# A change to a kernel

A Trainium2 kernel in raw Bass. Each change is traced through the code before it is run; then its result is given, and at the end why.

## The inputs

From the reference program:

~~~python
D_MODEL = 1024
BATCH = 1
SEQ = 256
DEPTH = 1
D_MIX = D_MODEL
ATTN_WIDTH = D_MIX // 2
N_DIFF_HEADS = 4
DIFF_HEAD_DIM = ATTN_WIDTH // (2 * N_DIFF_HEADS)
DIFF_V_DIM = 2 * DIFF_HEAD_DIM
ATTN_QK = N_DIFF_HEADS * 2 * DIFF_HEAD_DIM
POOL_WIDTH = D_MIX - ATTN_WIDTH
POOL_WINDOWS = (2, 4, 8, 16)
N_POOL_GROUPS = len(POOL_WINDOWS)
POOL_GROUP_DIM = POOL_WIDTH // N_POOL_GROUPS
D_IN_PROJ = 2 * ATTN_QK + ATTN_WIDTH + POOL_WIDTH
ROPE_THETA = 500000.0
ROPE_DIM = DIFF_HEAD_DIM // 4
Q_BLOCK = 128
N_EXPERTS = 32
TOP_K = 4
D_EXPERT = D_MODEL
SWIGLU_LIMIT = 7.0
SWIGLU_ALPHA = 1.702
MOE_BLOCK = 128
PLE_DIM = 256
EPS = 1e-6
N_Q_HEADS = 8
N_KV_HEADS = 2
GROUP = N_Q_HEADS // N_KV_HEADS
HEAD_DIM = 64
ROT_DIM = HEAD_DIM // 4
WINDOW = 128
ATTN_BLOCK = 128
ATTN_WIDTH_2 = N_Q_HEADS * HEAD_DIM
KV_WIDTH = N_KV_HEADS * HEAD_DIM
HGRN_HEADS = 4
HGRN_KEY_DIM = 128
HGRN_VAL_DIM = 128
HGRN_KEY_WIDTH = HGRN_HEADS * HGRN_KEY_DIM
HGRN_WIDTH = HGRN_HEADS * HGRN_VAL_DIM
def setup_inputs(seed=0):
    out = dict(first_inputs(seed))
    for name, value in second_inputs(seed + 1).items():
        if name != "x":
            out[name + "_2"] = value
    return out
def setup_inputs(seed=0):
    import zlib
    import numpy as np
    out = dict(_drawn_inputs(seed))
    spreads = {}
    factors = {'lam_k2': 5.372,
     'b_gate': 3.732,
     'b_up': 8.0,
     'b_down': 6.212,
     'ple_gate_norm': 6.747,
     'ple_post_norm': 5.24,
     'norm1_w_2': 4.134,
     'q_norm_w_2': 8.0,
     'k_norm_w_2': 7.299,
     'attn_sinks_2': 200.0,
     'hgrn_lower_bounds_2': 2.836,
     'hgrn_norm_w_2': 20.326,
     'b_router_group_2': 64.0,
     'b_router_expert_2': 64.0,
     'norm2_w_2': 8.0,
     'w_router_group_2': 3.638,
     'w_router_expert_2': 3.527,
     'w_gate_experts_2': 3.305,
     'w_up_experts_2': 3.115,
     'w_down_experts_2': 3.111}
    for name, (base, spread) in spreads.items():
        noise = np.random.default_rng([zlib.crc32(name.encode()), seed]).standard_normal(out[name].shape)
        drawn = base * np.exp(spread * noise) if base else spread * noise
        out[name] = __import__('jax').numpy.asarray(drawn.astype(out[name].dtype))
    for name, factor in factors.items():
        out[name] = (out[name] * factor).astype(out[name].dtype)
    return out
~~~

## The kernel

This version passes the check below. Parts that the changes do not touch are left out, as marked.

~~~python
import math
from contextlib import ExitStack
import numpy as np
import concourse.bass as bass
from concourse import mybir
from concourse.bass import ds
F32 = mybir.dt.float32
I32 = mybir.dt.int32
BF16 = mybir.dt.bfloat16
ALU = mybir.AluOpType
ACT = mybir.ActivationFunctionType
X = mybir.AxisListType.X
P = 128
T = 256
TT = T // P
D = 1024
DC = D // P
EPS = 1e-6
NEG = -1.0e30
E = 32
# ... lines 21 to 24 left out
SLOTS = 6
SLOT = 4096
ROPE_THETA = 500000.0
ROT = 16
# ... lines 29 to 36 stand in the diff
    sems = {}
    def sem(name):
        if name not in sems:
            sems[name] = ctx.enter_context(nc.semaphore(name))
        return sems[name]
    def sb(name, shape, dt=F32):
        return ctx.enter_context(nc.sbuf_tensor(name, shape, dt))
    with ctx:
        ring = sb("ring", [P, SLOTS, SLOT])
        h = sb("h", [P, TT, D])
        xs = sb("xs", [P, TT, D])
        xT = sb("xT", [P, DC, T])
        Z = sb("Z", [P, TT, 4864])
        scr = sb("scr", [P, 9216])
        ps = ctx.enter_context(nc.psum_tensor("ps", [P, 8, 512], F32))
        ident = sb("ident", [P, P])
        zeros = sb("zeros", [P, P])
        ones = sb("ones", [P, P])
# ... lines 55 to 58 left out
        iota = sb("iota", [P, CAP])
        sel = sb("sel", [P, E + 1])
# ... lines 61 to 67 stand in the diff
        posf = sb("posf", [P, 2 * TT])
        ang = sb("ang", [P, 4, 8])
# ... lines 70 to 78 left out
        lbc = sb("lbc", [P, 2, 4])
        lb = sb("lb", [P, 3, 4])
# ... lines 81 to 83 left out
        def bank(k):
            return ps[:, k, :]
        ss, ms, rt, rstd = (st[:, 2 * k:2 * k + 2] for k in range(4))
        qss, qms, qrt, qrs = (st[:, 8 + 32 * k:40 + 32 * k] for k in range(4))
# ... lines 88 to 98 left out
        post = Z[:, 1, 3840:4864]
        bias_gu = Z[:, 0, 0:512]
        bias_dn = Z[0:E, 0, 2048:3072]
        act_g, act_t, act_h = (Z[:, 0, 3072 + 512 * k:3584 + 512 * k] for k in range(3))
        moe = Z[:, 1, :]
        wrt = moe[:, 0:256].rearrange("p (c e) -> p c e", c=DC)
        wrt2 = scr[:, 5120:5632].rearrange("p (c e) -> p c e", c=DC)
# ... lines 106 to 112 stand in the diff
        rank = moe[:, 616:1128].rearrange("p (a r) -> p a r", a=TT)
# ... lines 114 to 122 left out
        gates_T = moe[0:E, 3496:3496 + T]
        rows = (scr[:, 1024:1536], moe[:, 3432:3688])
        def cols(name, lo, n):
            src = w[name][0].rearrange("(p c) n -> p c n", p=P)
            return src[:, :, lo:lo + n], src.shape[1], n
        PARTS = (K, Q, U, V)
        PART_LO = {Q: 0, K: 512, V: 1024, U: 1536}
        front = [cols("w_in", PART_LO[part], 512) for part in PARTS]
        front += [(w["w_out"][0].rearrange("(c p) n -> p c n", p=P)[:, :, 512 * k:512 * (k + 1)], DC, 512) for k in range(2)]
# ... lines 132 to 143 stand in the diff
        FF = (1024, 512)
# ... lines 145 to 150 left out
        NR = (32, 36)
# ... lines 152 to 193 left out
        def middle_full(i):
            s = i % SLOTS
# ... lines 196 to 203 stand in the diff
        sA1 = scr[:, 2304:4352].rearrange("p (g k) -> p g k", k=T)
        pT2 = scr[:, 4352:7424].rearrange("p (g q) -> p g q", q=P)
        ao = scr[:, 8192:9216].rearrange("p (a n) -> p a n", a=TT)
        hq, fg = Z[:, 0, 3840:4864], Z[:, 1, 3840:4864]
# ... lines 208 to 224 left out
        def _(sp):
            for a in range(TT):
                sp.dma_start(h[:, a, :], w["x"][0, a * P:(a + 1) * P, :]).then_inc(sem(f"x_loaded{a}"), 16)
            sp.dma_start(gcol[:, A_NORM, :], w["attn_norm"][0].rearrange("(p c) -> p c", p=P)).then_inc(sem("gain_loaded"), 16)
            for s, (src, c, n) in enumerate(front):
                sp.dma_start(slot(s, c, n), src).then_inc(full[s], 16)
            n_late = [0]
            def late(dst, src):
# ... lines 233 to 241 stand in the diff
            late(brt[:, :], w["b_router"][0].partition_broadcast(P))
            late(brt2[:, 0:4], w["b_router_group_2"][0].partition_broadcast(P))
# ... lines 244 to 273 left out
            experts(0, lambda s: sp.wait_ge(sem("proj"), 2 * s + 2) if s < 4 else sp.wait_ge(sem("out1"), 2 * s - 6))
            for i, ((src, c, n), _) in enumerate(middle):
                s = i % SLOTS
                if i < SLOTS:
                    sp.wait_ge(free[s], E)
                else:
                    sp.wait_ge(sem("dense2"), middle[i - SLOTS][1])
                sp.dma_start(slot(s, c, n), src).then_inc(full[s], 16)
# ... lines 282 to 288 stand in the diff
        def _(pool):
            done = [0]
            def step(ins):
                ins.then_inc(sem("pool_chain"), 1)
                done[0] += 1
                pool.wait_ge(sem("pool_chain"), done[0])
# ... lines 295 to 299 left out
                               pattern=[[-1, P]], channel_multiplier=1).then_inc(sem("ident"), 1)
# ... lines 301 to 330 left out
            pool.wait_ge(sem("ident"), 1)
# ... lines 332 to 339 left out
            for dst, src in ((wrt, w["w_router"][0].rearrange("(c p) e -> p c e", p=P)),
# ... lines 341 to 343 left out
                             (bias_gu[3 * E:4 * E, :], w["b_up"][0][:, 512:1024]),
# ... lines 345 to 350 stand in the diff
                v = pair[:, level, :].rearrange("p (b j) -> p b j", j=n)
# ... lines 352 to 360 left out
        def _(act):
            def load(dst, src, name="small_loaded"):
                act.dma_start(dst, src, allow_slow_non_contiguous=src.shape[-1] * src.ap[-1][0] != src.shape[-1]).then_inc(sem(name), 16)
# ... lines 364 to 370 stand in the diff
            norm(A_NORM, lambda a: act.wait_ge(sem(f"x_loaded{a}"), 16))
            for k, name in enumerate(("positions", "positions_2")):
# ... lines 373 to 385 left out
            def leave_z(j):
                part, a = PARTS[j // 2], j % 2
                act.wait_ge(sem("proj"), j + 1)
                act.wait_ge(sem("rstd"), 1)
# ... lines 390 to 392 left out
                lo = PART_LO[part]
# ... lines 394 to 396 left out
            act.wait_ge(sem("mean_sq"), QK_NTH[0])
            act.activation(qrt[:, 16:32], qms[:, 16:32], ACT.Sqrt).then_inc(sem("root"), 1)
# ... lines 399 to 402 left out
            act.wait_ge(sem("mean_sq"), QK_NTH[1])
            act.activation(qrt[:, 0:16], qms[:, 0:16], ACT.Sqrt).then_inc(sem("root"), 1)
# ... lines 405 to 431 left out
            act.wait_ge(sem("mean_sq"), SUB_NTH)
            act.activation(qrt[:, 0:8], qms[:, 0:8], ACT.Sqrt).then_inc(sem("root"), 1)
            act.wait_ge(sem("mix_turned"), TT + 2)
            act.copy(xT[:, 0:4, P:2 * P], bank(7).rearrange("p (g t) -> p g t", g=4)).then_inc(sem("mix_copied_act"), 1)
            def experts(k, ready):
# ... lines 437 to 439 left out
                if k == 1:
                    act.wait_ge(sem("group_max"), 1)
                    for a in range(TT):
                        act.activation(few[:, 100 + 4 * a:104 + 4 * a], logit[:, a, 0:4], ACT.Exp, bias=few[:, 8 + a:9 + a],
                                       accum_out=few[:, 12 + a:13 + a]).then_inc(sem("group_exp"), 1)
# ... lines 445 to 461 left out
                def leave_hid(q, p):
                    after(act, k, q, "pe", "hid", p)
                    lo, n = ((T, T), (0, P))[k]
                    act.copy(hid[:, lo:lo + n], bank(7)[:, T:T + n]).then_inc(done_by(q, "act", "hid"), 1)
                def leave_y(q, p, n, s0):
                    stage(act, k, q, n, s0, "down")
                    act.copy(y[:, 0:(512, 256)[k]], bank((7, 5)[k])[:, 0:(512, 256)[k]]).then_inc(done_by(q, "act", "y"), 1)
                def leave_rows(q, p):
                    after(act, k, q, "pe", "gathered", p)
                    act.copy(rows[k], bank(6)[:, 0:(512, 256)[k]]).then_inc(done_by(q, "act", "rows"), 1)
# ... lines 472 to 483 stand in the diff
                        leave_rows(q, p + 1)
# ... lines 485 to 496 left out
                with act.If(n > 0):
                    with act.Fori(0, n) as p:
# ... lines 499 to 501 left out
                        leave_back(q, p)
# ... lines 503 to 554 stand in the diff
                act.wait_ge(sem("row_max"), 3 + a)
                for g in range(8):
                    act.activation(sc[:, g, :], sc[:, g, :], ACT.Exp, bias=qss[:, 8 * a + g:8 * a + g + 1],
                                   accum_out=qms[:, 8 * a + g:8 * a + g + 1]).then_inc(sem("probs"), 1)
            act.activation(qrt[:, 0:16], qrt[:, 0:16], ACT.Exp).then_inc(sem("sink_exp"), 1)
# ... lines 560 to 567 left out
            act.wait_ge(sem("mean_sq"), HG_NTH)
            act.activation(qrt[:, 0:8], qms[:, 0:8], ACT.Sqrt).then_inc(sem("root"), 1)
# ... lines 570 to 575 left out
        def _(dve):
            done = [0]
            def step(ins):
                ins.then_inc(sem("dve_chain"), 1)
                done[0] += 1
                dve.wait_ge(sem("dve_chain"), done[0])
            tt, ts, stt = dve.tensor_tensor, dve.tensor_scalar, dve.scalar_tensor_tensor
            def norm(k):
                dve.wait_ge(sem("norm_sumsq"), 2 * (k + 1))
                ts(ms, ss, 1.0 / D, EPS, ALU.mult, ALU.add).then_inc(sem("mean_sq"), 1)
                dve.wait_ge(sem("root"), NORM_NTH[k])
                step(dve.reciprocal(rstd, rt))
                for a in range(TT):
                    ts(xs[:, a, :], h[:, a, :], rstd[:, a:a + 1], None, ALU.mult).then_inc(sem("norm_xs"), 1)
                for b in range(4):
                    a, half = b // 2, b % 2
                    dve.wait_ge(sem("norm_turned"), 4 * k + b + 1)
                    tt(xT[:, 4 * half:4 * half + 4, a * P:(a + 1) * P], bank(b).rearrange("p (c t) -> p c t", c=4),
                       gcol[:, k, 4 * half:4 * half + 4, None].broadcast_to([P, 4, P]), ALU.mult)\
                        .then_inc(sem("norm_xT"), 1)
# ... lines 596 to 598 left out
                ts(qms[:, 0:ngroup], qss[:, 0:ngroup], 1.0 / width, EPS, ALU.mult, ALU.add).then_inc(sem("mean_sq"), 1)
                dve.wait_ge(sem("root"), nth)
# ... lines 601 to 615 left out
                dve.wait_ge(sem("norm_turned"), b + 1)
                tt(xT[:, 4 * half:4 * half + 4, a * P:(a + 1) * P], bank(4 + b).rearrange("p (c t) -> p c t", c=4),
                   gcol[:, A_NORM, 4 * half:4 * half + 4, None].broadcast_to([P, 4, P]), ALU.mult)\
                    .then_inc(sem("norm_xT"), 1)
            dve.wait_ge(sem("norm_sumsq"), 2)
            ts(ms, ss, 1.0 / D, EPS, ALU.mult, ALU.add).then_inc(sem("mean_sq"), 1)
            dve.wait_ge(sem("root"), NORM_NTH[A_NORM])
            dve.reciprocal(rstd, rt).then_inc(sem("rstd"), 1)
# ... lines 624 to 650 left out
                ts(means_qk[:, part], sums_qk[:, part], 1.0 / 64, EPS, ALU.mult, ALU.add).then_inc(sem("mean_sq"), 1)
                dve.wait_ge(sem("root"), nth)
# ... lines 653 to 705 left out
            for a in range(TT):
                tt(xs[:, a, 0:512].rearrange("p (g d) -> p g d", d=P), o[:, 4 * a:4 * a + 4, :],
                   subln[:, None, :].broadcast_to([P, 4, P]), ALU.mult).then_inc(sem("mix_ready"), 1)
            dve.wait_ge(sem("mix_turned"), TT + 1)
            dve.tensor_copy(xT[:, 0:4, 0:P], bank(6).rearrange("p (g t) -> p g t", g=4)).then_inc(sem("mix_copied_dve"), 1)
            dve.wait_ge(sem("late_loaded"), 16 * N_LATE)
            def residual(k, b):
                n, a = b // 2, b % 2
# ... lines 714 to 720 stand in the diff
                n, a = b // 2, b % 2
                dve.wait_ge(sem("norm_turned"), 4 * (F_NORM, N2_NORM)[k] + b + 1)
                tt(hT[:, 4 * n:4 * n + 4, a * P:(a + 1) * P], bank(TURN_BANKS[k][b]).rearrange("p (c t) -> p c t", c=4),
                   gchunk[:, k, 4 * n:4 * n + 4, None].broadcast_to([P, 4, P]), ALU.mult).then_inc(sem("norm_xT"), 1)
            def experts(k):
# ... lines 726 to 734 left out
                dve.wait_ge(sem("norm_sumsq"), 2 * ((F_NORM, N2_NORM)[k] + 1))
                ts(ms, ss, 1.0 / D, EPS, ALU.mult, ALU.add).then_inc(sem("mean_sq"), 1)
                dve.wait_ge(sem("root"), NORM_NTH[(F_NORM, N2_NORM)[k]])
# ... lines 738 to 740 left out
                for a in range(TT):
                    ins = stt(out=logit[:, a, 0:NR[k]], in0=bank(6)[:, NR[k] * a:NR[k] * (a + 1)], scalar=rstd[:, a:a + 1],
# ... lines 743 to 829 left out
                def leave(q, p):
                    if k == 0:
                        after(dve, k, q, "pe", "hid", p)
                        dve.tensor_copy(hid[:, 0:T], bank(5)[:, 0:T]).then_inc(done_by(q, "dve", "hid"), 1)
# ... lines 834 to 841 left out
                for r in range(1, ROUNDS[k]):
                    ins = ranks_in(r)
# ... lines 844 to 855 left out
                row = few[0:1, 64:112]
# ... lines 857 to 859 left out
                step(ts(r1, r1, 1.0, float(E), ALU.add, ALU.mult))
                step(tt(r1, r1, row[:, 1:17], ALU.add))
# ... lines 862 to 874 stand in the diff
                        choose(q, p + 1)
# ... lines 876 to 890 left out
                with dve.If(n > 0):
                    with dve.Fori(0, n) as p:
# ... lines 893 to 897 left out
                        gate(q, p, e, r)
# ... lines 899 to 944 stand in the diff
                if k < 2:
                    ins = dve.tensor_copy(qT2[:, :, k * P:(k + 1) * P], bank(4 + k).rearrange("p (i t) -> p i t", i=4))
                else:
# ... lines 948 to 954 stand in the diff
                step(ts(v, v, lb[:, 1, i:i + 1], lb[:, 0, i:i + 1], ALU.mult, ALU.add))
            dve.wait_ge(sem("q_sig"), 1)
            step(tt(hq, hq, xs[:, 0, :], ALU.mult))
            ts(k_e, fg, -1.0, 1.0, ALU.mult, ALU.add).then_inc(sem("level"), 1)
            tt(q_e, hq, fg, ALU.mult).then_inc(sem("level"), 1)
# ... lines 960 to 964 left out
            for k in range(4):
                kv, half = k % 2, k // 2
# ... lines 967 to 1043 left out
            ts(qms[:, 0:8], qss[:, 0:8], 1.0 / P, EPS, ALU.mult, ALU.add).then_inc(sem("mean_sq"), 1)
            dve.wait_ge(sem("root"), HG_NTH)
            step(dve.reciprocal(qrs[:, 0:8], qrt[:, 0:8]))
            step(tt(o, po, qrs[:, 0:8, None].broadcast_to([P, 8, P]), ALU.mult))
            for a in range(TT):
                v = o2[:, 512 * a:512 * (a + 1)]
# ... lines 1050 to 1056 stand in the diff
                dve.wait_ge(sem("branch_turned"), a + 3)
                dve.tensor_copy(Z[:, a, 768:1280], bank(4 + a)).then_inc(sem("branch_copied"), 1)
# ... lines 1059 to 1065 stand in the diff
                tt(xs[:, a, r], xs[:, a, r], t, ALU.add).then_inc(sem("mixed"), 1)
# ... lines 1067 to 1072 left out
        def _(pe):
            def turn(dst, src, c, stride, n, who):
# ... lines 1075 to 1085 stand in the diff
                turn(bank(4 + b), h[:, b // 2, :], 4 * (b % 2), DC, 4, "norm_turned")
            def project_in(j):
                u, a = j // 2, j % 2
                pe.wait_ge(sem("norm_xT"), 2 * a + 2)
# ... lines 1090 to 1099 left out
            for k in range(4):
                for i in range(4):
                    lo = 512 * (k % 2) + P * i
# ... lines 1103 to 1185 left out
                last.then_inc(sem("norm_turned"), 1)
# ... lines 1187 to 1194 left out
            def experts(k):
# ... lines 1196 to 1198 left out
                for n in range(2):
                    pe.wait_ge(sem("norm_xT"), 4 * (F_NORM, N2_NORM)[k] + 2 * n + 2)
# ... lines 1201 to 1206 left out
                for a in range(TT):
# ... lines 1208 to 1218 stand in the diff
                pe.matmul(rk[:, E:2 * E], ones[:, :], msk[:, 0], start=True, stop=False)
# ... lines 1220 to 1340 left out
                row = bank(7)[0:1, 410:443]
# ... lines 1342 to 1345 left out
                if k == 0:
                    def chained(p, prev):
# ... lines 1348 to 1358 stand in the diff
                        hid_turn(q, p)
# ... lines 1360 to 1366 stand in the diff
                    def overlapped(p, n, s0, prev=None):
# ... lines 1368 to 1401 left out
            def dense(dst, lhs, rhs, nc_):
                for c in range(nc_):
                    last = pe.matmul(dst, lhs(c), rhs(c), start=c == 0, stop=c == nc_ - 1)
# ... lines 1405 to 1437 stand in the diff
                    for x in range(2):
                        lo = (2 * a + x) * P
# ... lines 1440 to 1448 stand in the diff
                for i in range(4):
                    last = pe.transpose(bank(4 + a)[:, i * P:(i + 1) * P], Z[:, a, i * P:(i + 1) * P], ident[:, :])
# ... lines 1451 to 1547 left out
            for a in range(TT):
                for n in range(4):
                    out_o, v_n = bank(6 + a)[:, n * P:(n + 1) * P], slice(768 + n * P, 768 + (n + 1) * P)
                    last = pe.matmul(out_o, by_tile[:, n, a, :], Z[:, a, v_n], start=True, stop=a == 0)
# ... lines 1552 to 1561 stand in the diff
                    .then_inc(sem("dense2"), 1)
            for a in range(TT):
                pe.wait_ge(sem("branch_ready"), a + 3)
# ... lines 1565 to 1571 stand in the diff
                dense(bank((6, 7, 4, 5)[b]), lambda c: Z[:, a, 768 + c * P:768 + (c + 1) * P],
                      lambda c: v_h[:, c, 512 * n:512 * (n + 1)], 4).then_inc(sem("dense2"), 1)
# ... lines 1574 to 1576 left out
            pe.wait_ge(sem("mix_copied_act"), 5)
# ... lines 1578 to 1591 stand in the diff
         "norm1_w_2", "w_in_2", "q_norm_w_2", "k_norm_w_2", "attn_sinks_2", "hgrn_lower_bounds_2", "hgrn_norm_w_2",
# ... lines 1593 to 1607 left out
~~~

## The check

Each version is built for the chip and then run in the instruction-level simulator with its race detector on. The run must end, and the outputs must be finite and agree with the reference within bounds. A version can fail by a data race, a semaphore race, a deadlock, NaN or inf, wrong values, a read of memory that it has not written, or a refusal by the build. The simulator fills memory that was never written with NaN and refuses most reads of bytes that still belong to an earlier tile. The race detector takes semaphore waits and drains, with what follows from them, as order. Queue order serves between TensorE's matmuls and transposes, except in the row-tile case below; on another engine it does not order a compute instruction's write after an earlier compute instruction's read, whatever the distance. It also counts as data races, when nothing orders them, two engines on one PSUM bank and 32-partition quadrant, reads included; two matmuls from different row tiles of one tiling mode into one bank and quadrant; and two Pool instructions in which different Q7 cores both read or both write the same 16 partitions, the cores being counted from each operand's start partition. A wait on an engine's compute instruction covers its earlier compute instructions. Most reads of SBUF or PSUM bytes last written under another tensor's name are refused, padding included.

## Change 1, to the kernel above

~~~diff
--- before.py
+++ after.py
@@ -29,8 +29,9 @@
 LEVELS = 7
 LAMBDA_INIT = 0.8 - 0.6 * math.exp(-0.3 * 0)
 A_NORM, F_NORM, G_NORM, N1_NORM, N2_NORM = range(5)
-NORM_NTH = (1, 5, 6, 8, 11)
-QK_NTH, SUB_NTH, EMB_NTH, QK2_NTH, HG_NTH = (2, 3), 4, 7, 9, 10
+NORM_NTH = (1, 5, 7, 8, 11)
+QK_NTH, SUB_NTH, EMB_NTH, QK2_NTH, HG_NTH = (2, 3), 4, 6, 9, 10
+BIAS_AT, EMB_AT = 6, 12
 Q, K, U, V = range(4)
 def two_blocks(nc, w, out):
     ctx = ExitStack()
@@ -61,7 +62,7 @@
         pcol = sb("pcol", [P, 1])
         thr = sb("thr", [P, sum(ROUNDS) - 2])
         gcol = sb("gcol", [P, 5, DC])
-        gchunk = sb("gchunk", [P, 2, DC])
+        gchunk = sb("gchunk", [P, 4, DC])
         sel2 = sb("sel2", [P, 36])
         freq = sb("freq", [P, ROT // 2])
         posi = sb("posi", [P, 2 * TT], I32)
@@ -106,7 +107,7 @@
         part = scr[:, 2048:2304]
         STRIPS = (4, 2)
         hT = xs[:, :, :].rearrange("p a n -> p (a n)").rearrange("p (c t) -> p c t", t=T)
-        squares_out = scr[:, 6144:8192].rearrange("p (a n) -> p a n", a=TT)
+        squares_out = scr[:, 6400:8448].rearrange("p (a n) -> p a n", a=TT)
         TURN_BANKS = ((2, 3, 6, 7), (0, 1, 2, 3))
         logit = moe[:, 288:360].rearrange("p (a e) -> p a e", a=TT)
         msk, gat, eqs, pre = (moe[:, 360 + 64 * k:424 + 64 * k].rearrange("p (a e) -> p a e", a=TT) for k in range(4))
@@ -132,12 +133,14 @@
         def slot(s, c, n):
             return ring[:, s, 0:c * n].rearrange("p (c n) -> p c n", c=c)
         W2 = "w_in_2"
-        middle = [(cols("w_ple_proj", 0, 1024), 4), (cols("w_ple_gate", 0, 512), 6), (cols("w_ple_gate", 512, 512), 8),
-                  (cols(W2, 0, 512), 10), (cols(W2, 512, 256), 12), (cols(W2, 768, 512), 14),
-                  (cols(W2, 1280, 512), 16), (cols(W2, 1792, 512), 18), (cols(W2, 2304, 512), 20),
-                  (cols(W2, 2816, 512), 22), (cols(W2, 3328, 512), 24), (cols(W2, 3840, 512), 26),
-                  (cols(W2, 4352, 512), 28), (cols("w_branch_attn_2", 0, 1024), 32),
-                  (cols("w_branch_hgrn_2", 0, 1024), 36), (cols("w_out_2", 0, 512), 38), (cols("w_out_2", 512, 512), 40)]
+        def chunks(name, lo, n):
+            return w[name][0].rearrange("(c p) n -> p c n", p=P)[:, :, lo:lo + n], DC, n
+        middle = [(chunks("w_ple_gate", 0, 512), 3), (chunks("w_ple_gate", 512, 512), 4),
+                  (chunks(W2, 0, 512), 6), (chunks(W2, 512, 256), 8), (chunks(W2, 768, 512), 10),
+                  (chunks(W2, 1280, 512), 12), (chunks(W2, 1792, 512), 14), (chunks(W2, 2304, 512), 16),
+                  (chunks(W2, 2816, 512), 18), (chunks(W2, 3328, 512), 20), (chunks(W2, 3840, 512), 22),
+                  (chunks(W2, 4352, 512), 24), (cols("w_branch_attn_2", 0, 1024), 28),
+                  (cols("w_branch_hgrn_2", 0, 1024), 32), (cols("w_out_2", 0, 512), 34), (cols("w_out_2", 512, 512), 36)]
         in_slot = [len(range(s, len(middle), SLOTS)) for s in range(SLOTS)]
         FULL0 = ([1] * SLOTS, [1 + E + n for n in in_slot])
         FREE0 = ([0] * SLOTS, [E] * SLOTS)
@@ -196,8 +199,10 @@
             return full[s], 16 * (1 + E + i // SLOTS + 1)
         p_tok = scr[:, 0:512].rearrange("p (a n) -> p a n", a=TT)
         pT = scr[:, 512:1024].rearrange("p (c t) -> p c t", t=T)
-        emb = scr[:, 2048:4096].rearrange("p (a n) -> p a n", a=TT)
-        junk2 = scr[:, 4096:6144].rearrange("p (a n) -> p a n", a=TT)
+        w_p = scr[:, 2304:4352].rearrange("p (c n) -> p c n", c=2)
+        emb = scr[:, 4352:6400].rearrange("p (a n) -> p a n", a=TT)
+        diag = scr[:, 8448:8704].rearrange("p (a t) -> p a t", a=TT)
+        scale_row = scr[:, 8704:8960]
         qT2 = scr[:, 0:1024].rearrange("p (i t) -> p i t", t=T)
         kT2 = scr[:, 1024:1280]
         sA0 = scr[:, 1280:2304].rearrange("p (g k) -> p g k", k=P)
@@ -233,9 +238,9 @@
                 n_late[0] += 1
                 sp.dma_start(dst, src, allow_slow_non_contiguous=src.shape[-1] * src.ap[-1][0] != src.shape[-1])\
                     .then_inc(sem("late_loaded"), 16)
-            for k, name in enumerate(("ffn_norm", "ple_gate_norm", "norm1_w_2", "norm2_w_2")):
-                late(gcol[:, k + 1, :], w[name][0].rearrange("(p c) -> p c", p=P))
-            for k, name in enumerate(("ffn_norm", "norm2_w_2")):
+            for k, name in ((F_NORM, "ffn_norm"), (N2_NORM, "norm2_w_2")):
+                late(gcol[:, k, :], w[name][0].rearrange("(p c) -> p c", p=P))
+            for k, name in enumerate(("ffn_norm", "norm2_w_2", "ple_gate_norm", "norm1_w_2")):
                 late(gchunk[:, k, :], w[name][0].rearrange("(c p) -> p c", p=P))
             for k, name in enumerate(("q_norm_w_2", "k_norm_w_2")):
                 late(qkw2[:, k, :], w[name][0].partition_broadcast(P))
@@ -282,7 +287,7 @@
             last_use = [max(x[1] for x in middle[s::SLOTS]) for s in range(SLOTS)]
             experts(1, lambda s: sp.wait_ge(sem("dense2"), last_use[s]))
             for a in range(TT):
-                sp.wait_ge(sem("moe_out"), TT + a + 1)
+                sp.wait_ge(sem("moe_out"), 4 + a + 1)
                 sp.dma_start(out[0, a * P:(a + 1) * P, :], h[:, a, :]).then_inc(sem("stored"), 16)
             sp.wait_ge(sem("stored"), 16 * TT)
         @block.gpsimd
@@ -345,6 +350,7 @@
                              (bias_dn, w["b_down"][0])):
                 pool.dma_start(dst, src).then_inc(sem("router_loaded"), 16)
             pool.dma_start(p_tok, w["p"][0, 0].rearrange("(a p) n -> p a n", p=P)).then_inc(sem("p_loaded"), 16)
+            pool.dma_start(w_p, w["w_ple_proj"][0].rearrange("(p c) n -> p c n", p=P)).then_inc(sem("p_loaded"), 16)
             step(pool.memset(pair[:, :, :], 1.0))
             for level in range(LEVELS - 1):
                 n = 2 ** level
@@ -364,7 +370,7 @@
             def norm(k, ready):
                 for a in range(TT):
                     ready(a)
-                    act.activation(squares_out[:, a, :] if k in (F_NORM, N2_NORM) else xs[:, a, :], h[:, a, :], ACT.Square,
+                    act.activation(squares_out[:, a, :] if k else xs[:, a, :], h[:, a, :], ACT.Square,
                                    accum_out=ss[:, a:a + 1]).then_inc(sem("norm_sumsq"), 1)
                 act.wait_ge(sem("mean_sq"), NORM_NTH[k])
                 act.activation(rt, ms, ACT.Sqrt).then_inc(sem("root"), 1)
@@ -472,12 +478,24 @@
                 q = f"m{k}_"
                 leave_rows(q, 0)
                 if k == 0:
-                    with act.Fori(0, E) as p:
+                    def chained(p):
                         sigmoid(q, p, p, 0)
                         leave_back(q, p)
                         leave_rows(q, p + 1)
                         leave_hid(q, p)
                         leave_y(q, p, p, 0)
+                    with act.Fori(0, EMB_AT) as p:
+                        chained(p)
+                    act.wait_ge(sem("p_turned"), 1)
+                    act.copy(pT, bank(5).rearrange("p (c t) -> p c t", c=2)).then_inc(sem("p_copied"), 1)
+                    for a in range(TT):
+                        act.wait_ge(sem("emb_dense"), a + 1)
+                        act.activation(squares_out[:, a, :], ps[:, 4:6, :].rearrange("p b n -> p (b n)"), ACT.Square,
+                                       accum_out=qss[:, a:a + 1]).then_inc(sem("emb_sumsq"), 1)
+                    act.wait_ge(sem("mean_sq"), EMB_NTH)
+                    act.activation(qrt[:, 0:2], qms[:, 0:2], ACT.Sqrt).then_inc(sem("root"), 1)
+                    with act.Fori(EMB_AT, E) as p:
+                        chained(p)
                 else:
                     def overlapped(p, n, s0, prev=None):
                         sigmoid(q, p, n, s0)
@@ -503,52 +521,45 @@
                         leave_hid(q, p)
                         leave_y(q, p, p, 0)
             experts(0, lambda a: act.wait_ge(sem("residual"), 3 + a))
-            norm(G_NORM, lambda a: act.wait_ge(sem("moe_out"), a + 1))
-            act.wait_ge(sem("p_turned"), 1)
-            act.copy(pT, bank(4).rearrange("p (c t) -> p c t", c=2)).then_inc(sem("p_copied"), 1)
-            for a in range(TT):
-                act.wait_ge(sem("dense2"), 2 + 2 * a)
-                act.activation(junk2[:, a, :], ps[:, 2 * a:2 * a + 2, :].rearrange("p b n -> p (b n)"), ACT.Square,
-                               accum_out=ss[:, a:a + 1]).then_inc(sem("emb_sumsq"), 1)
-            act.wait_ge(sem("mean_sq"), EMB_NTH)
-            act.activation(rt, ms, ACT.Sqrt).then_inc(sem("root"), 1)
+            norm(G_NORM, lambda a: act.wait_ge(sem("moe_out"), 2 * a + 2))
+            act.wait_ge(sem("rstd"), 2)
+            def leave_gate(b):
+                a, n = b // 2, b % 2
+                act.wait_ge(sem("dense2"), b + 1)
+                act.activation(xs[:, a, 512 * n:512 * (n + 1)], bank(b), ACT.Sigmoid, scale=rstd[:, a:a + 1]).then_inc(sem("ple_gate"), 1)
             for b in range(4):
-                n, a = b // 2, b % 2
-                act.wait_ge(sem("dense2"), 5 + b)
-                act.activation(xs[:, a, 512 * n:512 * (n + 1)], bank(4 + b), ACT.Sigmoid).then_inc(sem("ple_gate"), 1)
-            norm(N1_NORM, lambda a: act.wait_ge(sem("embedded"), a + 1))
+                leave_gate(b)
+            norm(N1_NORM, lambda a: act.wait_ge(sem("embedded"), 2 * a + 2))
+            act.wait_ge(sem("rstd"), 3)
             def leave(i):
-                act.wait_ge(sem("dense2"), 9 + i)
+                act.wait_ge(sem("dense2"), 5 + i)
                 b, a = bank(i % 2), i % 2
+                by_row = rstd[:, a:a + 1]
                 if i < 2:
-                    ins = act.copy(Z[:, a, 0:512].rearrange("p (i j d) -> p j i d", i=4, j=2),
-                                   b.rearrange("p (j i d) -> p j i d", j=2, i=4))
+                    ins = act.activation(Z[:, a, 0:512].rearrange("p (i j d) -> p j i d", i=4, j=2),
+                                         b.rearrange("p (j i d) -> p j i d", j=2, i=4), ACT.Identity, scale=by_row)
                 elif i < 4:
-                    ins = act.copy(Z[:, a, 512:768], b[:, 0:256])
-                elif i < 6:
-                    ins = act.copy(hq[:, 512 * a:512 * (a + 1)], b)
-                elif i < 8:
-                    ins = act.activation(fg[:, 512 * a:512 * (a + 1)], b, ACT.Sigmoid)
+                    ins = act.activation(Z[:, a, 512:768], b[:, 0:256], ACT.Identity, scale=by_row)
                 elif i < 12:
                     lo = 768 + 512 * ((i - 8) // 2)
-                    ins = act.copy(Z[:, a, lo:lo + 512], b)
+                    ins = act.activation(Z[:, a, lo:lo + 512], b, ACT.Identity, scale=by_row)
                 else:
                     lo = 1792 + 512 * ((i - 12) // 2)
-                    ins = act.activation(Z[:, a, lo:lo + 512], b, ACT.Sigmoid)
+                    ins = act.activation(Z[:, a, lo:lo + 512], b, ACT.Sigmoid, scale=by_row)
                 ins.then_inc(sem("d2_copied"), 1)
             for i in range(4):
                 leave(i)
             act.wait_ge(sem("mean_sq"), QK2_NTH)
             act.activation(qrt[:, 0:20], qms[:, 0:20], ACT.Sqrt).then_inc(sem("root"), 1)
-            for i in range(4, 8):
-                leave(i)
             act.wait_ge(sem("lb_diff"), 1)
             act.activation(lb[:, 0, :], lb[:, 2, :], ACT.Sigmoid).then_inc(sem("lb_sig"), 1)
-            act.wait_ge(sem("d2_copied"), 6)
+            act.wait_ge(sem("hq_scaled"), 2)
             act.activation(xs[:, 0, :], hq, ACT.Sigmoid).then_inc(sem("q_sig"), 1)
+            act.wait_ge(sem("hq_scaled"), 4)
+            act.activation(fg, fg, ACT.Sigmoid).then_inc(sem("f_sig"), 1)
             for i in range(8, 12):
                 leave(i)
-            act.wait_ge(sem("d2_copied"), 12)
+            act.wait_ge(sem("d2_copied"), 8)
             for a in range(TT):
                 act.activation(g_sig[a], Z[:, a, 1280:1792], ACT.Sigmoid).then_inc(sem("g_sig"), 1)
             for a, sc in enumerate((sA0, sA1)):
@@ -714,7 +725,7 @@
                 if k == 0:
                     dve.wait_ge(sem("out1"), b + 1)
                 else:
-                    dve.wait_ge(sem("dense2"), 37 + b)
+                    dve.wait_ge(sem("dense2"), 33 + b)
                 v = h[:, a, 512 * n:512 * n + 512]
                 tt(v, bank(((4, 5, 0, 1), (4, 5, 6, 7))[k][b]), v, ALU.add).then_inc(sem("residual"), 1)
             def leave_turned(k, b):
@@ -862,13 +873,27 @@
                 step(ts(r1, r1, float(ROUNDS[k] * E - 1), None, ALU.min))
                 dve.tensor_copy(lst[0:1, 0:33], row[:, 0:33]).then_inc(sem("list"), 1)
                 if k == 0:
-                    with dve.Fori(0, E) as p:
+                    def chained(p):
                         gate(q, p, p, p)
                         choose(q, p + 1)
                         activate(q, p, p, 0)
                         choose_bias(q, p + 1)
                         leave(q, p)
                         gather(q, p + 1)
+                    with dve.Fori(0, EMB_AT) as p:
+                        chained(p)
+                    for a in range(TT):
+                        dve.wait_ge(sem("emb_dense"), a + 1)
+                        dve.tensor_copy(emb[:, a, :], ps[:, 4:6, :].rearrange("p b n -> p (b n)")).then_inc(sem("emb_copied"), 1)
+                    dve.wait_ge(sem("emb_sumsq"), 2)
+                    ts(qms[:, 0:2], qss[:, 0:2], 1.0 / D, EPS, ALU.mult, ALU.add).then_inc(sem("mean_sq"), 1)
+                    dve.wait_ge(sem("root"), EMB_NTH)
+                    step(dve.reciprocal(qrs[:, 0:2], qrt[:, 0:2]))
+                    for a in range(TT):
+                        ins = stt(out=emb[:, a, :], in0=emb[:, a, :], scalar=qrs[:, a:a + 1], in1=post, op0=ALU.mult, op1=ALU.mult)
+                    step(ins)
+                    with dve.Fori(EMB_AT, E) as p:
+                        chained(p)
                     after(dve, k, q, "dve", "picked", E)
                 else:
                     def overlapped(p, n, s0):
@@ -899,46 +924,73 @@
                         activate(q, p, p, 0)
                         leave(q, p)
                         after(dve, k, q, "pe", "scattered", p)
-                for a in range(TT):
-                    if k == 0:
-                        ins = tt(h[:, a, :], ps[:, 2 * a:2 * a + 2, :].rearrange("p b n -> p (b n)"), h[:, a, :], ALU.add)
-                    else:
+                if k == 1:
+                    for a in range(TT):
                         row = h[:, a, :].rearrange("p (t n) -> p t n", t=4)
-                        ins = tt(row, ps[:, 0:4, 256 * a:256 * (a + 1)], row, ALU.add)
-                    ins.then_inc(sem("moe_out"), 1)
+                        tt(row, ps[:, 0:4, 256 * a:256 * (a + 1)], row, ALU.add).then_inc(sem("moe_out"), 1)
             experts(0)
-            norm(G_NORM)
-            dve.wait_ge(sem("emb_sumsq"), 2)
-            ts(ms, ss, 1.0 / D, EPS, ALU.mult, ALU.add).then_inc(sem("mean_sq"), 1)
-            dve.wait_ge(sem("root"), EMB_NTH)
-            step(dve.reciprocal(rstd, rt))
-            for a in range(TT):
-                step(stt(out=emb[:, a, :], in0=ps[:, 2 * a:2 * a + 2, :].rearrange("p b n -> p (b n)"),
-                         scalar=rstd[:, a:a + 1], in1=post, op0=ALU.mult, op1=ALU.mult))
-            for b in range(4):
-                n, a = b // 2, b % 2
-                r = slice(512 * n, 512 * (n + 1))
+            def half(v, b):
+                return v[:, b // 2, 512 * (b % 2):512 * (b % 2) + 512]
+            def moe_sum(b):
+                tt(half(h, b), bank(b), half(h, b), ALU.add).then_inc(sem("moe_out"), 1)
+            def leave_turned_2(k, b):
+                a, n = b // 2, b % 2
+                dve.wait_ge(sem("norm_turned"), 4 * k + b + 1)
+                tt(xT[:, 4 * n:4 * n + 4, a * P:(a + 1) * P], bank(4 + b).rearrange("p (c t) -> p c t", c=4),
+                   gchunk[:, k, 4 * n:4 * n + 4, None].broadcast_to([P, 4, P]), ALU.mult).then_inc(sem("norm_xT"), 1)
+            def token_scale(k):
+                dve.wait_ge(sem("norm_sumsq"), 2 * (k + 1))
+                ts(ms, ss, 1.0 / D, EPS, ALU.mult, ALU.add).then_inc(sem("mean_sq"), 1)
+                dve.wait_ge(sem("root"), NORM_NTH[k])
+                dve.reciprocal(rstd, rt).then_inc(sem("rstd"), 1)
+            moe_sum(0)
+            moe_sum(1)
+            leave_turned_2(G_NORM, 0)
+            leave_turned_2(G_NORM, 1)
+            moe_sum(2)
+            moe_sum(3)
+            token_scale(G_NORM)
+            leave_turned_2(G_NORM, 2)
+            leave_turned_2(G_NORM, 3)
+            tt(lb[:, 2, :], lbc[:, 0, :], lbc[:, 1, :], ALU.subtract).then_inc(sem("lb_diff"), 1)
+            def embed(b):
                 dve.wait_ge(sem("ple_gate"), b + 1)
-                step(tt(emb[:, a, r], emb[:, a, r], xs[:, a, r], ALU.mult))
-                ins = tt(h[:, a, r], h[:, a, r], emb[:, a, r], ALU.add)
-                if n == 0:
-                    step(ins)
-                else:
-                    ins.then_inc(sem("embedded"), 1)
-            tt(lb[:, 2, :], lbc[:, 0, :], lbc[:, 1, :], ALU.subtract).then_inc(sem("lb_diff"), 1)
-            norm(N1_NORM)
+                step(tt(half(emb, b), half(emb, b), half(xs, b), ALU.mult))
+                tt(half(h, b), half(h, b), half(emb, b), ALU.add).then_inc(sem("embedded"), 1)
+            for b in range(3):
+                embed(b)
+            leave_turned_2(N1_NORM, 0)
+            leave_turned_2(N1_NORM, 1)
+            embed(3)
+            leave_turned_2(N1_NORM, 2)
+            leave_turned_2(N1_NORM, 3)
+            token_scale(N1_NORM)
+            dve.wait_ge(sem("rstd"), 3)
+            for a in range(TT):
+                ts(diag[:, a, :], ident[:, :], rstd[:, a:a + 1], None, ALU.mult).then_inc(sem("diag"), 1)
+            dve.wait_ge(sem("scale_row"), 1)
+            step(dve.tensor_copy(scale_row, bank(7)[:, 0:T]))
             dve.wait_ge(sem("d2_copied"), 4)
             qk2 = Z[:, :, 0:640].rearrange("p a (g d) -> p a g d", d=64)
             sq2 = scr[:, 4352:5632].rearrange("p (a g d) -> p a g d", a=TT, g=10)
             step(tt(sq2, qk2, qk2, ALU.mult))
             step(dve.tensor_reduce(qss[:, 0:20].rearrange("p (a g) -> p a g", a=TT), sq2, X, ALU.add))
             ts(qms[:, 0:20], qss[:, 0:20], 1.0 / 64, EPS, ALU.mult, ALU.add).then_inc(sem("mean_sq"), 1)
+            def scale_tokens(i):
+                dve.wait_ge(sem("dense2"), 5 + i)
+                v = (hq, fg)[i // 2 - 2][:, 512 * (i % 2):512 * (i % 2 + 1)].rearrange("p (x t) -> p x t", x=2)
+                tt(v, bank(i % 2).rearrange("p (x t) -> p x t", x=2), scale_row[:, None, :].broadcast_to([P, 2, T]), ALU.mult)\
+                    .then_inc(sem("hq_scaled"), 1)
+            for i in range(4, 6):
+                scale_tokens(i)
             dve.wait_ge(sem("root"), QK2_NTH)
             step(dve.reciprocal(qrs[:, 0:20], qrt[:, 0:20]))
             for a in range(TT):
                 step(tt(qk2[:, a], qk2[:, a], qrs[:, 10 * a:10 * a + 10, None].broadcast_to([P, 10, 64]), ALU.mult))
                 for v, k, n in ((qk2[:, a, 0:8, :], 0, 8), (qk2[:, a, 8:10, :], 1, 2)):
                     step(tt(v, v, qkw2[:, k, None, :].broadcast_to([P, n, 64]), ALU.mult))
+            for i in range(6, 8):
+                scale_tokens(i)
             rope(qk2, 1, 10)
             for k in range(3):
                 dve.wait_ge(sem("qk_turned"), 4 + k + 1)
@@ -948,7 +1000,7 @@
                     ins = dve.tensor_copy(kT2, bank(6)[:, 0:T])
                 ins.then_inc(sem("qk2_copied"), 1)
             dve.wait_ge(sem("lb_sig"), 1)
-            dve.wait_ge(sem("d2_copied"), 8)
+            dve.wait_ge(sem("f_sig"), 1)
             step(ts(lb[:, 1, :], lb[:, 0, :], -1.0, 1.0, ALU.mult, ALU.add))
             for i in range(4):
                 v = fg[:, T * i:T * (i + 1)]
@@ -1050,7 +1102,7 @@
                 tt(v, v, Z[:, a, 1280:1792], ALU.mult).then_inc(sem("branch_ready"), 1)
             for b in range(4):
                 a, n = b // 2, b % 2
-                dve.wait_ge(sem("dense2"), 29 + b)
+                dve.wait_ge(sem("dense2"), 25 + b)
                 r = slice(512 * n, 512 * (n + 1))
                 tt(xs[:, a, r], bank(b), Z[:, a, 1792 + 512 * n:2304 + 512 * n], ALU.mult).then_inc(sem("branch_a"), 1)
             for a in range(TT):
@@ -1059,7 +1111,7 @@
             dve.wait_ge(sem("branch_a"), 4)
             for b in range(4):
                 a, n = b // 2, b % 2
-                dve.wait_ge(sem("dense2"), 33 + b)
+                dve.wait_ge(sem("dense2"), 29 + b)
                 r = slice(512 * n, 512 * (n + 1))
                 t = scr[:, 2048 + 512 * b:2560 + 512 * b]
                 step(tt(t, bank((6, 7, 4, 5)[b]), Z[:, a, 2816 + 512 * n:3328 + 512 * n], ALU.mult))
@@ -1075,11 +1127,6 @@
                 for i in range(n):
                     last = pe.transpose(dst[:, i * P:(i + 1) * P], src[:, c + i:c + i + stride * (P - 1) + 1:stride], ident[:, :])
                 last.then_inc(sem(who), 1)
-            def norm(k):
-                for b in range(4):
-                    if b % 2 == 0:
-                        pe.wait_ge(sem("norm_xs"), 2 * (k - 2) + b // 2 + 1)
-                    turn(bank(b), xs[:, b // 2, :], 4 * (b % 2), DC, 4, "norm_turned")
             pe.wait_ge(sem("ident"), 1)
             for b in range(4):
                 pe.wait_ge(sem(f"x_loaded{b // 2}"), 16)
@@ -1208,11 +1255,10 @@
                     last = pe.matmul(bank(6)[:, NR[k] * a:NR[k] * (a + 1)], part[:, a * P:(a + 1) * P],
                                      (sel[:, 0:E], sel2[:, :])[k], start=True, stop=True)
                 last.then_inc(sem("logits"), 1)
-                if k == 1:
-                    nothing = zeros[:, :].bitcast(BF16)
-                    for b in range(4):
-                        for a in range(TT):
-                            pe.matmul(bank(b)[:, a * T:(a + 1) * T], nothing[:, 0:P], nothing, start=True, stop=True)
+                nothing = zeros[:, :].bitcast(BF16)
+                for b in range(4):
+                    pe.matmul(bank(b).rearrange("p (a n) -> p a n", a=TT), nothing[:, 0:P],
+                              nothing[:, None, :].broadcast_to([P, TT, T]), start=True, stop=True)
                 pe.wait_ge(sem("chosen"), k + 1)
                 rk = bank(5)[:, 0:64]
                 pe.matmul(rk[:, 0:E], tri[:, :], msk[:, 0], start=True, stop=True)
@@ -1348,11 +1394,6 @@
                         gate_up(q, p, *main(p, 0))
                         if prev is not None:
                             scatter(q, prev)
-                        else:
-                            for a in range(TT):
-                                for j in range(2):
-                                    pe.matmul(bank(2 * a + j), gates_T[:, a * P:(a + 1) * P], bias_dn[:, 512 * j:512 * (j + 1)],
-                                              start=True, stop=True, skip_group_check=True)
                         back_turn(q, p)
                         gather_rows(q, p + 1)
                         after(pe, k, q, "act", "back", p)
@@ -1360,7 +1401,32 @@
                         turn_rows(q, p + 1)
                         down(q, p, *main(p, 0))
                     chained(0, None)
-                    with pe.Fori(0, E - 1) as n:
+                    with pe.Fori(0, BIAS_AT - 1) as n:
+                        chained(n + 1, n)
+                    for a in range(TT):
+                        for j in range(2):
+                            pe.matmul(bank(2 * a + j), gates_T[:, a * P:(a + 1) * P], bias_dn[:, 512 * j:512 * (j + 1)],
+                                      start=False, stop=True, skip_group_check=True)
+                    with pe.Fori(BIAS_AT - 1, EMB_AT - 1) as n:
+                        chained(n + 1, n)
+                    pe.wait_ge(sem("p_loaded"), 32)
+                    for c in range(2):
+                        for a in range(TT):
+                            last = pe.transpose(bank(5)[:, c * T + a * P:c * T + (a + 1) * P], p_tok[:, a, c:256:2], ident[:, :])
+                    last.then_inc(sem("p_turned"), 1)
+                    pe.wait_ge(sem("p_copied"), 1)
+                    for a in range(TT):
+                        if a == 1:
+                            pe.wait_ge(sem("emb_sumsq"), 1)
+                            pe.wait_ge(sem("emb_copied"), 1)
+                        for n in range(2):
+                            for c in range(2):
+                                last = pe.matmul(bank(4 + n), pT[:, c, a * P:(a + 1) * P], w_p[:, c, 512 * n:512 * (n + 1)],
+                                                 start=c == 0, stop=c == 1)
+                        last.then_inc(sem("emb_dense"), 1)
+                    pe.wait_ge(sem("emb_sumsq"), 2)
+                    pe.wait_ge(sem("emb_copied"), 2)
+                    with pe.Fori(EMB_AT - 1, E - 1) as n:
                         chained(n + 1, n)
                     scatter(q, E - 1)
                 else:
@@ -1405,33 +1471,40 @@
                 return last
             def tile(a):
                 return lambda c: xT[:, c, a * P:(a + 1) * P]
-            norm(G_NORM)
+            def turn_half(k, b, who):
+                a, n = b // 2, b % 2
+                pe.wait_ge(sem(who), b + 1)
+                for i in range(4):
+                    last = pe.transpose(bank(4 + b)[:, i * P:(i + 1) * P], h[:, a, 512 * n + i * P:512 * n + (i + 1) * P], ident[:, :])
+                last.then_inc(sem("norm_turned"), 1)
+            def ple_gate(b):
+                a, n = b // 2, b % 2
+                pe.wait_ge(sem("norm_xT"), 4 * G_NORM + 2 * a + 2)
+                pe.wait_ge(*middle_full(n))
+                v = slot(n, DC, 512)
+                dense(bank(b), tile(a), lambda c: v[:, c, :], DC).then_inc(sem("dense2"), 1)
+            turn_half(G_NORM, 0, "moe_out")
+            turn_half(G_NORM, 1, "moe_out")
+            ple_gate(0)
+            turn_half(G_NORM, 2, "moe_out")
+            turn_half(G_NORM, 3, "moe_out")
+            ple_gate(1)
+            ple_gate(2)
             pe.wait_ge(sem("norm_xT"), 4 * G_NORM + 4)
-            pe.wait_ge(sem("p_loaded"), 16)
-            for c in range(2):
-                for a in range(TT):
-                    last = pe.transpose(bank(4)[:, c * T + a * P:c * T + (a + 1) * P], p_tok[:, a, c:256:2], ident[:, :])
-            last.then_inc(sem("p_turned"), 1)
-            pe.wait_ge(*middle_full(0))
-            pe.wait_ge(sem("p_copied"), 1)
-            v_p = slot(0, 2, 1024)
-            for a in range(TT):
-                for n in range(2):
-                    dense(bank(2 * a + n), lambda c: pT[:, c, a * P:(a + 1) * P],
-                          lambda c: v_p[:, c, 512 * n:512 * (n + 1)], 2).then_inc(sem("dense2"), 1)
-            for b in range(4):
-                n, a = b // 2, b % 2
-                pe.wait_ge(*middle_full(1 + n))
-                v = slot(1 + n, DC, 512)
-                dense(bank(4 + b), tile(a), lambda c: v[:, c, :], DC).then_inc(sem("dense2"), 1)
-            norm(N1_NORM)
-            pe.wait_ge(sem("norm_xT"), 4 * N1_NORM + 4)
-            def project(i):
-                m, a = 3 + i // 2, i % 2
+            turn_half(N1_NORM, 0, "embedded")
+            turn_half(N1_NORM, 1, "embedded")
+            ple_gate(3)
+            def copied(i):
+                if 4 <= i < 8:
+                    return sem("hq_scaled"), i - 3
+                return sem("d2_copied"), i + 1 if i < 4 else i - 3
+            def project(i, between=None):
+                m, a = 2 + i // 2, i % 2
+                pe.wait_ge(sem("norm_xT"), 4 * N1_NORM + (2 if i == 0 else 4))
                 if a == 0:
                     pe.wait_ge(*middle_full(m))
                 if i >= 2:
-                    pe.wait_ge(sem("d2_copied"), i - 1)
+                    pe.wait_ge(*copied(i - 2))
                 (_, _, n), _ = middle[m]
                 v = slot(m % SLOTS, DC, n)
                 if i in (4, 5, 6, 7):
@@ -1440,9 +1513,22 @@
                         last = dense(bank(i % 2)[:, x * T:(x + 1) * T], lambda c: v[:, c, lo:lo + P],
                                      lambda c: xT[:, c, :], DC)
                 else:
-                    last = dense(bank(i % 2)[:, 0:n], tile(a), lambda c: v[:, c, :], DC)
+                    for c in range(DC):
+                        if c == DC // 2 and between:
+                            between()
+                        last = pe.matmul(bank(i % 2)[:, 0:n], tile(a)(c), v[:, c, :], start=c == 0, stop=c == DC - 1)
                 last.then_inc(sem("dense2"), 1)
-            for i in range(8):
+            def turn_last_halves():
+                turn_half(N1_NORM, 2, "embedded")
+                turn_half(N1_NORM, 3, "embedded")
+            pe.wait_ge(sem("ple_gate"), 2)
+            project(0, turn_last_halves)
+            project(1)
+            for a in range(TT):
+                pe.wait_ge(sem("diag"), a + 1)
+                last = pe.matmul(bank(7)[:, a * P:(a + 1) * P], ones[:, :], diag[:, a, :], start=True, stop=True)
+            last.then_inc(sem("scale_row"), 1)
+            for i in range(2, 8):
                 project(i)
             pe.wait_ge(sem("roped"), 3)
             for a in range(TT):
@@ -1552,10 +1638,10 @@
                     if a == 1:
                         last = pe.matmul(out_o, cross_A[:, n, :], Z[:, 0, v_n], start=False, stop=True)
                 last.then_inc(sem("hgrn_o"), 1)
-            pe.wait_ge(*middle_full(13))
-            pe.wait_ge(sem("d2_copied"), 20)
+            pe.wait_ge(*middle_full(12))
+            pe.wait_ge(sem("d2_copied"), 16)
             pe.wait_ge(sem("branch_copied"), 2)
-            v_a, v_h = slot(13 % SLOTS, 4, 1024), slot(14 % SLOTS, 4, 1024)
+            v_a, v_h = slot(12 % SLOTS, 4, 1024), slot(13 % SLOTS, 4, 1024)
             for b in range(4):
                 a, n = b // 2, b % 2
                 dense(bank(b), lambda c: Z[:, a, c * P:(c + 1) * P], lambda c: v_a[:, c, 512 * n:512 * (n + 1)], 4)\
@@ -1565,7 +1651,7 @@
                 for c in range(4):
                     last = pe.transpose(bank(4 + a)[:, c * P:(c + 1) * P], o2[:, 512 * a + c:512 * (a + 1):4], ident[:, :])
                 last.then_inc(sem("branch_turned"), 1)
-            pe.wait_ge(*middle_full(14))
+            pe.wait_ge(*middle_full(13))
             pe.wait_ge(sem("branch_copied"), 4)
             for b in range(4):
                 a, n = b // 2, b % 2
@@ -1578,14 +1664,14 @@
             pe.wait_ge(sem("mix_copied_dve"), 3)
             for b in range(4):
                 n, a = b // 2, b % 2
-                pe.wait_ge(*middle_full(15 + n))
-                v = slot(3 + n, DC, 512)
+                pe.wait_ge(*middle_full(14 + n))
+                v = slot(2 + n, DC, 512)
                 dense(bank(4 + b), tile(a), lambda c: v[:, c, :], DC).then_inc(sem("dense2"), 1)
                 if b >= 1:
                     turn_h(1, b - 1)
             experts(1)
 N_SMALL = 2 + 4 + 3
-N_LATE = 4 + 2 + 2 + 7
+N_LATE = 2 + 4 + 2 + 7
 NAMES = ["x", "p", "positions", "attn_norm", "w_in", "q_norm", "k_norm", "lam_q1", "lam_k1", "lam_q2", "lam_k2",
          "subln", "w_pool", "pool_scale", "w_out", "ffn_norm", "w_router", "b_router", "w_gate", "b_gate", "w_up",
          "b_up", "w_down", "b_down", "ple_gate_norm", "w_ple_gate", "w_ple_proj", "ple_post_norm", "positions_2",
~~~

### Trace

1. Hunks in order.
 - Counters: `NORM_NTH`, `EMB_NTH` renumbered; `BIAS_AT, EMB_AT = 6, 12`.
 - `gchunk` grows to `[P, 4, DC]`; `squares_out` moves to scr 6400:8448.
 - `middle` loses the `w_ple_proj` entry, uses `chunks` layout, and dense2 counts fall by 4.
 - scr: `w_p` 2304:4352, `emb` 4352:6400, `diag` 8448:8704, `scale_row` 8704:8960.
 - sync: late loads re-split, `moe_out` wait becomes 4 + a + 1. Pool: `w_p` DMA, second increment of `p_loaded`.
 - ACT: `experts(0)` loop split at 12 with the embedding block (bank 5, banks 4:6, `emb_sumsq`, `qss`); G and N1 norms; `leave` scales by `rstd`; sigmoids of `hq` and `fg`.
 - DVE: the same loop split, `emb_copied`, `moe_sum`, `leave_turned_2`, `token_scale`, `embed`, `diag`, `scale_row`, `scale_tokens`; later dense2 waits minus 4.
 - PE: old `norm` removed; zero matmuls now for both k; bias matmuls accumulate at expert 6; embedding matmuls after expert 11; `turn_half`, `ple_gate`, `project`; slots renumbered; `N_LATE`.

2. Root and mean_sq order. The root increments come as A 1, QK 2 and 3, SUB 4, F 5, embedding 6 (inside `experts(0)`, after F), G 7, N1 8, QK2 9, HG 10, N2 11. The constants agree. `norm_sumsq`: G reaches 6, N1 reaches 8, and `2 * (k + 1)` gives 6 and 8. `N_LATE`: 2 gains + 4 chunk gains replace 4 + 2, total unchanged at 15.

3. Ring. Gates: `ple_gate(b)` uses slot n = b % 2, so slot 0 is last read at dense2 = 3 and slot 1 at 4; the table says 3 and 4. Projections 0 to 19 give dense2 5 to 24; entry 2 ends at 6, entry 11 at 24. Branch A is 25 to 28, branch H 29 to 32, out 33 to 36. DVE waits 25 + b, 29 + b, 33 + b match. Slots 12 % 6 = 0, 13 % 6 = 1, 14 and 15 in 2 and 3 match `slot(2 + n, ...)`.

4. Layout. `turn_half` transposes `h[:, a, 512 * n + i * P : ...]`, so chunk c = 4n + i holds rows c*128 + p. `chunks` and `gchunk` both use `"(c p)"`. Indices 2 and 3 of `gchunk` are G and N1 and equal k. Consistent. The row scale for `hq`, `fg` is ones.T @ diag = rstd per token on every partition, which is the required column scale.

5. `moe_out`: k = 0 now gives 4, k = 1 gives 5 and 6; sync waits 5 and 6. ACT `norm(G_NORM)` waits 2 and 4. Closed.

6. Trips of the split loops. ACT and DVE: `Fori(0, 12)` runs experts 0 to 11, then the block, then 12 to 31. PE: `chained(0, None)`, n = 0..4 gives 1 to 5, bias matmuls, n = 5..10 gives 6 to 11, block, n = 11..30 gives 12 to 31. All three stop after expert 11. No deadlock from a mismatch. The bias matmuls use `start=False` on banks 0 to 3 whose bits the zero matmuls set, so they add. By the Trainium skill, a matmul without `first_mm` accumulates where the bit is set; `nothing` is 512 columns, one bank. Legal.

7. Embedding block, PE against earlier readers. Transposes into bank 5 come after `down(q, 11)`, which needs `hid` and hence DVE's read of `bank(5)[:, 0:T]`. DVE's `gather(q, 12)` follows, and its bank stands in lines left out; not decided here.

8. Embedding block, the readers. PE: a = 0 writes `bank(4 + n)` for n = 0, 1, then `last.then_inc(sem("emb_dense"), 1)`. ACT: `act.wait_ge(sem("emb_dense"), a + 1)`, then Square over `ps[:, 4:6, :]`, incrementing `emb_sumsq`. DVE: `dve.wait_ge(sem("emb_dense"), a + 1)`, then `dve.tensor_copy(emb[:, a, :], ps[:, 4:6, :]...)`, incrementing `emb_copied`. Does anything order ACT's read against DVE's read for a = 0? ACT never waits on `emb_copied` here; its next wait is `emb_dense` 2, then `mean_sq` 6. DVE waits on `emb_sumsq` 2 only after both its copies. PE waits on both before a = 1, which orders the a = 1 writes after both reads but not the reads against each other.
 Values: at `emb_dense` = 1 both engines are released, both reading 128 partitions of banks 4 and 5, all four quadrants. At `emb_dense` = 2 the same again. The Trainium skill's PSUM page says ScalarE read with VectorE read on one bank and quadrant raises `PSUM_COLLISION`, and the check counts reads included.

9. Could an indirect path order them? ACT's `p_copied` precedes PE's dense and so precedes both reads; it puts ACT's copy before DVE's read, not ACT's Square. The DVE step chain is DVE only. `experts` handshakes (`done_by`) lie before expert 12 or after the block. For a = 0, ACT's Square and DVE's copy have the same single predecessor and their first common successor is PE's pair of waits. No order exists on any schedule. This is a bank conflict. The replaced code had ACT square first and DVE read the banks only after `root` at `EMB_NTH`, which was ordered.

10. Later code, briefly. `leave_turned_2(N1_NORM, 0)` writes `xT` tile 0 after `embed` waited `ple_gate` 1 to 3, so gates 0 and 1 have read it. Tile 1 is rewritten after `norm_turned` 15, which PE issues after `ple_gate(3)`. `project(0)` into bank 0 waits `ple_gate` 2. `scale_row` is copied from bank 7 under `step`. `copied(i)`: i = 4..7 uses `hq_scaled` 1..4, i = 8 uses `d2_copied` 5; matches ACT's order. `fg` overlaps `post`, whose last read is in the embedding block. Closed.

11. scr overlaps. `sq2` 4352:5632 over `emb` comes after `step` on `scale_row`, which covers the earlier reads. `w_p` over the first block's scr use depends on the pool wait in lines left out. The count `rstd` 2 and 3 holds if the left-out reciprocal in `experts` does not raise `rstd`; not decided.

12. Weighing. Deadlock, value and layout counts close. The fault in steps 8 and 9 holds on every schedule: ACT and DVE read PSUM banks 4 and 5 released by the same `emb_dense` value. The forecast is a data race reported as a PSUM bank conflict, met midway through `experts(0)`. Left-out lines could add other faults but cannot remove this one.

Verdict before the run: it fails with a data race (chance of passing: 4 in 100).

### Result

The version failed with a data race.

~~~text
PsumBankConflict: PSUM bank conflict (core 0): Activation READ(ps) and the earlier DVE READ(ps) both use PSUM bank 4, partitions 0-31, and nothing orders them: the earlier instruction is DVE instruction #263 and engine Activation is only synchronized with DVE instructions through #261.
Prior Instruction I-1234 : DVE TensorCopy wait:S[emb_dense]>=1 out=[dt.float32@scr_set+4352:[[9216, 128], [1, 1024]]] in=[dt.float32@ps_set+2048:[[4096, 128], [1, 1024]]]  update:S[emb_copied]++1
Current Instruction I-612 : ACT Activation wait:S[emb_dense]>=1 out=[dt.float32@scr_set+6400:[[9216, 128], [1, 1024]], dt.float32@st_set+8:[[160, 128], [1, 1]]] in=[dt.float32@ps_set+2048:[[4096, 128], [1, 1024]], 0, 1, 0] func=ActivationFunctionType.Square  update:S[emb_sumsq]++1
~~~

## Trying a fix

Steps 8 and 9 found it: the Activation READ is I-612, ACT's Square, and the DVE READ is I-1234, the `emb` copy; both wait only for `emb_dense` >= 1 and use bank 4, partitions 0-31. DVE must wait for `emb_sumsq` instead.

~~~diff
--- before.py
+++ after.py
@@ -884,5 +884,5 @@
                         chained(p)
                     for a in range(TT):
-                        dve.wait_ge(sem("emb_dense"), a + 1)
+                        dve.wait_ge(sem("emb_sumsq"), a + 1)
                         dve.tensor_copy(emb[:, a, :], ps[:, 4:6, :].rearrange("p b n -> p (b n)")).then_inc(sem("emb_copied"), 1)
                     dve.wait_ge(sem("emb_sumsq"), 2)
~~~

ACT's Square of tile a now completes before DVE's copy of it. PE already waits for `emb_copied` 1 before tile 1, so ACT's second Square follows DVE's first copy. The chain has no cycle: ACT needs only `emb_dense`, and DVE needs only ACT. No count or space changes. The remaining risk is a second fault, such as scratch reuse by `w_p` or `emb` against left-out lines; printed waits elsewhere close. Chance of passing: 82 in 100.

The patched version passed the check.

The pass confirms the order for both tiles, not just the reported pair. The patch cures the fault and gives up only the overlap of the two reads. The cause's "must wait" is too strong: ordering ACT after DVE would also serve. The forecast's "ACT needs only `emb_dense`" misses `p_turned`, and `emb_dense` 2 itself follows `emb_copied` 1; neither closes a cycle. The patched version was not run on a chip.

## Why change 1 failed

The deciding rule is in the check and the Trainium skill's PSUM page: two engines on one bank and quadrant conflict, reads included. Before the change, DVE read the banks only after `root` at `EMB_NTH`, which follows ACT's squares.

A chip is exposed too: where the reads overlap, that page reports `PSUM_COLLISION` and wrong data, here in `emb` or `qss`. Not run on a chip.

The trace in hindsight. The forecast was right; steps 8 and 9 decided it.

Step 1 is false in "`dense2` counts fall by 4": the first `w_ple_gate` entry goes from 6 to 3, a fall of 3; the others kept fall by 4.

Step 6 is false in "`nothing` is 512 columns": `zeros` is `[P, P]` fp32, so its BF16 view has 256 columns, and `broadcast_to([P, TT, T])` makes the 512.

Step 1 is also too wide in "uses `chunks` layout": the last four entries of `middle`, the two branches and the two of `w_out_2`, keep `cols`.

None of these touches the verdict. Step 7 (the bank of `gather`) and step 11 (the pool wait before `w_p`, the `rstd` count) rested on left-out lines; the patched version's pass settles them for the check, since the repair leaves those lines alone.

To carry over. When a change lets two engines use one PSUM bank and quadrant, even if both only read, look for waits that order one use after the other, directly or through other engines. A shared producer semaphore, and a producer that waits for both, order neither read after the other.
